# A change to a kernel

A Trainium2 kernel in Tile for eight cores. Each change is traced through the code before it is run; then its result is given, and at the end why.

## The inputs

From the reference program:

~~~python
D_MODEL = 1024
BATCH = 1
SEQ = 256
DEPTH = 1
EPS = 1e-6
PLE_DIM = 256
ATTN_HEADS = 16
HEAD_DIM = 64
ATTN_WIDTH = ATTN_HEADS * HEAD_DIM
MOBA_BLOCK = 256
MOBA_TOPK = 3
Q_CHUNK = 32
SSM_INNER = 2 * D_MODEL
SSM_HEADDIM = 64
SSM_HEADS = SSM_INNER // SSM_HEADDIM
SSM_GROUPS = 4
SSM_STATE = 128
SSM_CONV = 4
SSM_CHUNK = 128
CONV_DIM = SSM_INNER + 2 * SSM_GROUPS * SSM_STATE
DT_MIN = 0.001
DT_MAX = 0.1
D_FF = -(-8 * D_MODEL // (3 * 256)) * 256
IN_SPLITS = (ATTN_WIDTH, ATTN_WIDTH, ATTN_WIDTH, SSM_INNER, CONV_DIM, SSM_HEADS, D_MODEL, D_MODEL)
IN_DIM = sum(IN_SPLITS)
IN_OFFSETS = tuple(np.cumsum(IN_SPLITS)[:-1].tolist())
kernel_name = "hybrid_moba_mamba2_gated_block"
_drawn_inputs = setup_float32
def setup_float32(seed: int = 0) -> dict:
    key = jax.random.key(0)
    ks = jax.random.split(key, 24)
    f32 = jnp.float32
    def normal(k, shape, scale):
        return jax.random.normal(k, shape, f32) * scale
    def gain(k, shape):
        return 1.0 + 0.02 * jax.random.normal(k, shape, f32)
    dt0 = jnp.exp(jax.random.uniform(ks[9], (DEPTH, SSM_HEADS), f32, math.log(DT_MIN), math.log(DT_MAX)))
    return {
        "x": normal(ks[0], (BATCH, SEQ, D_MODEL), 1.0),
        "p": normal(ks[1], (DEPTH, BATCH, SEQ, PLE_DIM), 1.0),
        "ln1_g": gain(ks[2], (DEPTH, D_MODEL)),
        "w_in": normal(ks[3], (DEPTH, D_MODEL, IN_DIM), D_MODEL ** -0.5),
        "q_norm_g": gain(ks[4], (DEPTH, HEAD_DIM)),
        "k_norm_g": gain(ks[5], (DEPTH, HEAD_DIM)),
        "w_o_attn": normal(ks[6], (DEPTH, ATTN_WIDTH, D_MODEL), ATTN_WIDTH ** -0.5),
        "conv_w": normal(ks[7], (DEPTH, SSM_CONV, CONV_DIM), SSM_CONV ** -0.5),
        "conv_b": normal(ks[8], (DEPTH, CONV_DIM), 0.02),
        "dt_bias": dt0 + jnp.log(-jnp.expm1(-dt0)),
        "a_log": jnp.log(jax.random.uniform(ks[10], (DEPTH, SSM_HEADS), f32, 1.0, 16.0)),
        "d_skip": gain(ks[11], (DEPTH, SSM_HEADS)),
        "ssm_norm_g": gain(ks[12], (DEPTH, SSM_INNER)),
        "w_o_ssm": normal(ks[13], (DEPTH, SSM_INNER, D_MODEL), SSM_INNER ** -0.5),
        "w_out": normal(ks[14], (DEPTH, D_MODEL, D_MODEL), D_MODEL ** -0.5),
        "ln2_g": gain(ks[15], (DEPTH, D_MODEL)),
        "w_gate_up": normal(ks[16], (DEPTH, D_MODEL, 2 * D_FF), D_MODEL ** -0.5),
        "w_down": normal(ks[17], (DEPTH, D_FF, D_MODEL), D_FF ** -0.5),
        "ln3_g": gain(ks[18], (DEPTH, D_MODEL)),
        "w_ple_gate": normal(ks[19], (DEPTH, D_MODEL, D_MODEL), D_MODEL ** -0.5),
        "w_ple_proj": normal(ks[20], (DEPTH, PLE_DIM, D_MODEL), PLE_DIM ** -0.5),
    }
def setup_float32(seed=0):
    import zlib
    import numpy as np
    out = dict(_drawn_inputs(seed))
    spreads = {}
    factors = {'ln1_g': 3.549,
     'q_norm_g': 8.0,
     'k_norm_g': 8.0,
     'conv_b': 4.29,
     'd_skip': 7.98,
     'ssm_norm_g': 6.063,
     'ln2_g': 4.598,
     'ln3_g': 8.0}
    for name, (base, spread) in spreads.items():
        noise = np.random.default_rng([zlib.crc32(name.encode()), seed]).standard_normal(out[name].shape)
        drawn = base * np.exp(spread * noise) if base else spread * noise
        out[name] = __import__('jax').numpy.asarray(drawn.astype(out[name].dtype))
    for name, factor in factors.items():
        out[name] = (out[name] * factor).astype(out[name].dtype)
    return out
def setup_inputs():
    return {k: jnp.asarray(v).astype(jnp.bfloat16) for k, v in setup_float32(0).items()}
~~~

## The kernel

This version passes the check below.

~~~python
import contextlib
import concourse.bass as bass
from concourse import mybir
BF = mybir.dt.bfloat16
FH = mybir.dt.float16
F32 = mybir.dt.float32
AF = mybir.ActivationFunctionType
OP = mybir.AluOpType
AX = mybir.AxisListType
NEG = -1.0e30
EPS = 1e-6
SH = ("core_a", "core_b", "hbm")
def input_shard_spec():
    return {
        "w_o_attn": (None, SH, None),
        "w_o_ssm": (None, SH, None),
        "w_down": (None, SH, None),
        "dt_bias": (None, SH),
        "a_log": (None, SH),
        "d_skip": (None, SH),
        "ssm_norm_g": (None, SH),
    }
def kernel(tc, ins, outs):
    nc = tc.nc
    G = [list(range(8))]
    out = outs[0][0]
    x = ins["x"][0]
    V, S, P, T = nc.vector, nc.scalar, nc.gpsimd, nc.tensor
    D = nc.sync
    pid = D.partition_id()
    with (
        tc.sbuf_pool(name="sb", bufs=1) as pool,
        tc.tile_pool(name="ps", bufs=8, space=bass.MemoryType.PSUM) as pp,
        contextlib.ExitStack() as stk,
    ):
        def sb(shape, dt, name):
            return pool.tile(shape, dt, name=name)
        nps = [0]
        def psum(shape, dt=F32):
            nps[0] += 1
            return pp.tile(shape, dt, name=f"p{nps[0]}", tag="b")
        def bc(ap, axis, n):
            a = ap.unsqueeze(axis)
            shp = list(a.shape)
            shp[axis] = n
            return a.to_broadcast(shp)
        def table(name):
            return S.preload_act_table_set(name)
        def after(later, earlier, kind=mybir.DependencyClass.NoSync):
            li = getattr(later, "ins", later)
            ei = getattr(earlier, "ins", earlier)
            tc.add_manual_dep(li, ei.name, mybir.DependencyInfo(kind, mybir.DependencyReason.DATA), reason="order")
        table("natural_log_exp_and_others")
        xt = sb([128, 2, 1024], BF, "xt")
        xv = x.rearrange("(c p) d -> p c d", p=128)
        for c in range(2):
            S.dma_start(out=xt[:, c, :], in_=xv[:, c, :])
        stg = sb([8, 128], BF, "stg")
        S.dma_start(out=stg[:], in_=ins["ln1_g"][0].rearrange("(a c) -> a c", c=128))
        wi = ins["w_in"][0].rearrange("(k p) n -> p k n", p=128)
        def loadw(name, off, n):
            t = sb([128, 8, n], BF, name)
            D.dma_start(out=t[:], in_=wi[:, :, bass.ds(off, n)])
            return t
        wdt = loadw("wdt", pid * 4 + 8192, 4)
        wx = loadw("wx", pid * 256 + 5120, 256)
        grp = pid // 2
        cst = sb([4, 4, 128], BF, "cst")
        cw = ins["conv_w"][0]
        D.dma_start(out=cst[:, 0:2, :].rearrange("k i c -> k (i c)"), in_=cw[:, bass.ds(pid * 256, 256)])
        D.dma_start(out=cst[:, 2:4, :], in_=cw[:, 2048:3072].rearrange("k (b c) -> k b c", b=2)[:, :, bass.ds(grp * 128, 128)])
        cbr = sb([1, 4, 128], BF, "cbr")
        cb = ins["conv_b"]
        D.dma_start(out=cbr[:, 0:2, :].rearrange("o a b -> o (a b)"), in_=cb[:, bass.ds(pid * 256, 256)])
        D.dma_start(out=cbr[:, 2:4, :], in_=cb[:, 2048:3072].rearrange("k (b c) -> k b c", b=2)[:, :, bass.ds(grp * 128, 128)])
        wB = loadw("wB", grp * 128 + 7168, 128)
        wC = loadw("wC", grp * 128 + 7680, 128)
        wz = loadw("wz", pid * 256 + 3072, 256)
        wq = loadw("wq", pid * 128, 128)
        wk = loadw("wk", pid * 128 + 1024, 128)
        wos = sb([128, 2, 1024], BF, "wos")
        D.dma_start(out=wos[:], in_=ins["w_o_ssm"][0].rearrange("(a p) n -> p a n", p=128))
        wv = loadw("wv", pid * 128 + 2048, 128)
        wg = loadw("wg", pid * 256 + 8224, 256)
        xrow = sb([32, 1024], BF, "xrow")
        D.dma_start(out=xrow[:], in_=x[bass.ds(pid * 32, 32), :])
        prow = sb([32, 256], BF, "prow")
        D.dma_start(out=prow[:], in_=ins["p"][0, 0][bass.ds(pid * 32, 32), :])
        woa = sb([128, 1024], BF, "woa")
        D.dma_start(out=woa[:], in_=ins["w_o_attn"][0])
        wout = sb([128, 8, 1024], BF, "wout")
        wov = ins["w_out"][0].rearrange("(k p) n -> p k n", p=128)
        for q in range(4):
            D.dma_start(out=wout[:, 2 * q:2 * q + 2, :], in_=wov[:, 2 * q:2 * q + 2, :])
        wgu = sb([128, 8, 2, 352], BF, "wgu")
        guv = ins["w_gate_up"][0].rearrange("(k p) (u n) -> p k u n", p=128, u=2)
        idf = sb([128, 128], F32, "idf")
        P.memset(idf[:], 1.0)
        P.affine_select(out=idf[:], in_=idf[:], compare_op=OP.is_equal, fill=0.0, base=0, pattern=[[-1, 128]], channel_multiplier=1)
        row = sb([1, 16], BF, "row")
        P.dma_start(out=row[:, 0:4], in_=ins["a_log"][:])
        P.dma_start(out=row[:, 4:8], in_=ins["dt_bias"][:])
        stq = sb([2, 128], BF, "stq")
        P.dma_start(out=stq[0:1, :].rearrange("o (j d) -> o j d", j=2), in_=bc(ins["q_norm_g"][:], 1, 2))
        P.dma_start(out=stq[1:2, :].rearrange("o (j d) -> o j d", j=2), in_=bc(ins["k_norm_g"][:], 1, 2))
        dcol = sb([4, 1], BF, "dcol")
        P.dma_start(out=dcol[:], in_=ins["d_skip"][0].unsqueeze(1))
        stg2 = sb([18, 128], BF, "stg2")
        P.dma_start(out=stg2[16:18, :], in_=ins["ssm_norm_g"][0].rearrange("(a c) -> a c", c=128))
        P.dma_start(out=stg2[0:8, :], in_=ins["ln2_g"][0].rearrange("(a c) -> a c", c=128))
        P.dma_start(out=stg2[8:16, :], in_=ins["ln3_g"][0].rearrange("(a c) -> a c", c=128))
        trih = sb([128, 128], FH, "trih")
        P.memset(trih[:], 1.0)
        P.affine_select(out=trih[:], in_=trih[:], compare_op=OP.is_ge, fill=0.0, base=0, pattern=[[1, 128]], channel_multiplier=-1)
        truh = sb([128, 128], FH, "truh")
        P.memset(truh[:], 1.0)
        P.affine_select(out=truh[:], in_=truh[:], compare_op=OP.is_gt, fill=0.0, base=0, pattern=[[-1, 128]], channel_multiplier=1)
        msQ = sb([128, 128], BF, "msQ")
        P.memset(msQ[:], 0.0)
        P.affine_select(out=msQ[:], in_=msQ[:], compare_op=OP.is_ge, fill=NEG, base=0, pattern=[[-1, 128]], channel_multiplier=1)
        sel = sb([4, 256], BF, "sel")
        P.memset(sel[:], 1.0)
        P.affine_select(out=sel[:], in_=sel[:], compare_op=OP.is_ge, fill=0.0, base=0, pattern=[[1, 256]], channel_multiplier=-64)
        P.affine_select(out=sel[:], in_=sel[:], compare_op=OP.is_ge, fill=0.0, base=63, pattern=[[-1, 256]], channel_multiplier=64)
        mhalf = sb([128, 1], F32, "mhalf")
        P.memset(mhalf[:], -0.5)
        ES = mybir.EngineType
        stk.enter_context(tc.manual_schedule(engines={ES.PE, ES.Activation, ES.DVE}))
        ones = sb([128, 512], BF, "ones")
        V.memset(ones[:], 1.0)
        eps = sb([128, 1], F32, "eps")
        V.memset(eps[:], EPS)
        half = sb([1, 256], BF, "half")
        V.memset(half[:], 0.5)
        raw = sb([128, 260], FH, "raw")
        V.memset(raw[:, 0:3], 0.0)
        blk = sb([128, 128], BF, "blk")
        V.memset(blk[:], 0.0)
        V.memset(blk[0:64, 0:64], 1.0)
        V.memset(blk[64:128, 64:128], 1.0)
        def warm(n):
            pw = psum([128, 512])
            for _ in range(n):
                T.matmul(pw[:], lhsT=ones[:, 0:128], rhs=ones[:], start=True, stop=True)
        def rsqrt(dst, src, n):
            S.activation(dst, src, AF.Ln, scale=1.0 / n, bias=eps[0:dst.shape[0], :])
            return S.activation(dst, dst, AF.Exp, scale=-0.5)
        warm(9)
        junk = sb([128, 2, 1024], BF, "junk")
        ssx = [sb([128, 2], F32, f"ssx{c}") for c in range(2)]
        rsx = [sb([128, 1], F32, f"rsx{c}") for c in range(2)]
        def sumsq(c):
            n = 576 if c == 0 else 384
            S.activation(junk[:, c, 0:n], xt[:, c, 0:n], AF.Square, accum_out=ssx[c][:, 0:1])
            V.scalar_tensor_tensor(junk[:, c, n:1024], xt[:, c, n:1024], 1.0, xt[:, c, n:1024], op0=OP.mult, op1=OP.mult, accum_out=ssx[c][:, 1:2])
        def rstd(c):
            V.tensor_tensor(rsx[c][:], ssx[c][:, 0:1], ssx[c][:, 1:2], op=OP.add)
            rsqrt(rsx[c][:], rsx[c][:], 1024)
        idb = sb([128, 128], BF, "idb")
        idh = sb([128, 128], FH, "idh")
        V.tensor_copy(idb[:], idf[:])
        V.tensor_copy(idh[:], idf[:])
        sumsq(0)
        rstd(0)
        prm = sb([128, 8], F32, "prm")
        sumsq(1)
        hT = sb([128, 8, 256], FH, "hT")
        dgr = [sb([128, 128], FH, f"dgr{c}") for c in range(2)]
        pts = []
        def xpose(c):
            for lo, hi in ((0, 4), (4, 5), (5, 8)):
                pt = psum([128, hi - lo, 128])
                pts.append(pt)
                for a in range(lo, hi):
                    T.matmul(pt[:, a - lo, :], lhsT=xt[:, c, 128 * a:128 * a + 128], rhs=dgr[c][:], start=True, stop=True)
        def hmul(c):
            t = slice(128 * c, 128 * c + 128)
            V.tensor_tensor(hT[:, 0:4, t], pts[3 * c][:], bc(prm[:, 0:4], 2, 128), op=OP.mult)
            V.tensor_scalar(hT[:, 4, t], pts[3 * c + 1][:, 0, :], prm[:, 4:5], None, op0=OP.mult)
            for a in range(5, 8):
                S.activation(hT[:, a, t], pts[3 * c + 2][:, a - 5, :], AF.Copy, scale=prm[:, a:a + 1])
        V.tensor_scalar(dgr[0][:], idh[:], rsx[0][:], None, op0=OP.mult)
        xpose(0)
        pst = psum([128, 8], BF)
        T.transpose(pst[:], stg[:], idb[0:8, 0:8])
        rstd(1)
        V.tensor_copy(prm[:], pst[:])
        S.activation(dgr[1][:], idh[:], AF.Copy, scale=rsx[1][:])
        hmul(0)
        xpose(1)
        hmul(1)
        warm(1)
        def projT(dst, w, c0, n=128, ks=range(8)):
            for k in ks:
                T.matmul(dst, lhsT=w[:, k, c0:c0 + n], rhs=hT[:, k, :], start=(k == 0), stop=(k == 7))
        pcw = psum([128, 26], BF)
        for i in range(4):
            T.transpose(pcw[:, 4 * i:4 * i + 4], cst[:, i, :], idb[0:4, 0:4])
        T.transpose(pcw[:, 16:18], stq[:], idb[0:2, 0:2])
        for i in range(4):
            T.transpose(pcw[:, 18 + 2 * i:19 + 2 * i], cbr[:, i, :], idb[0:1, 0:1])
        pdt = psum([128, 16])
        T.matmul(pdt[:, 8:16], lhsT=ones[0:1, 0:128], rhs=row[:, 0:8], start=True, stop=True)
        for c in range(2):
            for k in range(8):
                T.matmul(pdt[:, 4 * c:4 * c + 4], lhsT=hT[:, k, 128 * c:128 * c + 128], rhs=wdt[:, k, :], start=(k == 0), stop=False)
            T.matmul(pdt[:, 4 * c:4 * c + 4], lhsT=ones[0:1, 0:128], rhs=row[:, 4:8], start=False, stop=True)
        cwh = sb([128, 26], F32, "cwh")
        V.tensor_scalar(cwh[:, 0:16], pcw[:, 0:16], 0.5, None, op0=OP.mult)
        for i in range(18, 26, 2):
            V.tensor_scalar(cwh[:, i:i + 1], pcw[:, i:i + 1], 0.5, None, op0=OP.mult)
        gq = sb([128, 2], F32, "gq")
        V.tensor_scalar(gq[:, 0:1], pcw[:, 16:17], 0.125, None, op0=OP.mult)
        V.tensor_copy(gq[:, 1:2], pcw[:, 17:18])
        dgt = sb([128, 4, 128], FH, "dgt")
        def dtap(i, e):
            if e is V:
                V.tensor_scalar(dgt[:, i, :], idh[:], cwh[:, 12 + i:13 + i], None, op0=OP.mult)
            else:
                S.activation(dgt[:, i, :], idh[:], AF.Copy, scale=cwh[:, 12 + i:13 + i])
        dtap(0, S)
        dtap(1, S)
        dtap(2, V)
        dtr = sb([128, 16], F32, "dtr")
        V.tensor_copy(dtr[:], pdt[:])
        dtn = sb([128, 8], F32, "dtn")
        V.scalar_tensor_tensor(dtn[:], dtr[:, 0:8], -1.0, dtr[:, 0:8], op0=OP.mult, op1=OP.min)
        eA = sb([128, 4], F32, "eA")
        S.activation(eA[:], dtr[:, 8:12], AF.Exp)
        S.activation(dtn[:], dtn[:], AF.Exp)
        S.activation(dtn[:], dtn[:], AF.Ln, bias=1.0)
        dtap(3, V)
        dts = sb([128, 8], F32, "dts")
        V.scalar_tensor_tensor(dts[:], dtr[:, 0:8], 0.0, dtn[:], op0=OP.max, op1=OP.add)
        av = sb([128, 8], F32, "av")
        V.scalar_tensor_tensor(av[:].rearrange("p (c h) -> p c h", c=2), dts[:].rearrange("p (c h) -> p c h", c=2), -1.0, bc(eA[:], 1, 2), op0=OP.mult, op1=OP.mult)
        V.tensor_scalar(av[:], av[:], -60000.0, None, op0=OP.max)
        ah = sb([128, 8], FH, "ah")
        V.tensor_copy(ah[:], av[:])
        dA = sb([128, 8, 128], FH, "dA")
        for i in range(3, 8):
            P.tensor_scalar(dA[:, i, :], truh[:], av[:, i:i + 1], None, op0=OP.mult)
        def dA_act(i):
            S.activation(dA[:, i, :], truh[:], AF.Copy, scale=av[:, i:i + 1])
        u = [sb([128, 2, 256], F32, f"u{i}") for i in range(2)]
        pcv = []
        def tap0(i):
            S.activation(u[i // 2][:, i % 2, :], pcv[i][:], AF.Identity, scale=cwh[:, 4 * i + 3:4 * i + 4], bias=cwh[:, 18 + 2 * i:19 + 2 * i])
        def taps(i):
            for k in (2, 1, 0):
                d = 3 - k
                o = u[i // 2][:, i % 2, d:256]
                V.scalar_tensor_tensor(o, pcv[i][:, 0:256 - d], cwh[:, 4 * i + k:4 * i + k + 1], o, op0=OP.mult, op1=OP.add)
        for w, c0 in ((wx, 0), (wx, 128), (wB, 0), (wC, 0)):
            pcv.append(psum([128, 256]))
            projT(pcv[-1][:], w, c0)
        tap0(0)
        dA_act(0)
        dA_act(1)
        tap0(1)
        dA_act(2)
        tap0(2)
        table("exp_and_others")
        S.copy(raw[:, 3:259], pcv[3][:])
        taps(0)
        taps(1)
        taps(2)
        dec = sb([128, 2, 4, 128], BF, "dec")
        pR = []
        def decay(c):
            pR.append(psum([128, 4, 128]))
            for h in range(4):
                T.matmul(pR[c][:, h, :], lhsT=dA[:, 4 * c + h, :], rhs=trih[:], start=True, stop=True)
        xc = sb([128, 4, 256], BF, "xc")
        ths = [sb([128, 2, 256], F32, f"th{i}") for i in range(3)]
        def tanh(src, sc, th):
            S.activation(th, src, AF.Tanh, scale=sc)
        def glu(src, dst, th):
            V.scalar_tensor_tensor(dst, th, 1.0, src, op0=OP.add, op1=OP.mult)
        tanh(u[0][:], 1.0, ths[0][:])
        decay(0)
        pE = psum([128, 280])
        T.matmul(pE[:, 276:280], lhsT=truh[:], rhs=ah[:, 0:4], start=True, stop=True)
        for h in range(4):
            o = 64 * (h % 2)
            T.matmul(pE[o:o + 64, 128 * (h // 2):128 * (h // 2) + 128], lhsT=ah[:, 4 + h:5 + h].to_broadcast([128, 64]), rhs=trih[:], start=True, stop=True)
        for j in range(2):
            T.matmul(pE[:, 256 + j:257 + j], lhsT=sel[:, 128 * j:128 * j + 128], rhs=dcol[:], start=True, stop=True)
        T.matmul(pE[:, 258:276], lhsT=stg2[:], rhs=idb[0:18, 0:18], start=True, stop=True)
        pz = psum([128, 2, 256])
        projT(pz[:, 0, :], wz, 0)
        pu = psum([128, 256])
        T.matmul(pu[:], lhsT=cbr[0:1, 3, :], rhs=half[:], start=True, stop=False)
        for k in range(4):
            T.matmul(pu[:], lhsT=dgt[:, k, :], rhs=raw[:, k:k + 256], start=False, stop=(k == 3))
        decay(1)
        projT(pz[:, 1, :], wz, 128)
        glu(u[0][:], xc[:, 0:2, :], ths[0][:])
        tanh(u[1][:, 0, :], 1.0, ths[1][:, 0, :])
        tanh(pu[:], 1.0, ths[1][:, 1, :])
        glu(u[1][:, 0, :], xc[:, 2, :], ths[1][:, 0, :])
        glu(pu[:], xc[:, 3, :], ths[1][:, 1, :])
        small = sb([128, 20], F32, "small")
        V.tensor_copy(small[:], pE[:, 256:276])
        dsk, prm2 = small[:, 0:2], small[:, 2:20]
        dgd = sb([128, 2, 128], BF, "dgd")
        for j in range(2):
            V.tensor_scalar(dgd[:, j, :], idb[:], dsk[:, j:j + 1], None, op0=OP.mult)
        S.activation(dec[:, 0, :, :], pR[0][:], AF.Exp)
        S.activation(dec[:, 1, :, :], pR[1][:], AF.Exp)
        dtw = sb([128, 4], F32, "dtw")
        S.activation(dtw[:], pE[:, 276:280], AF.Exp)
        pxt = psum([128, 2, 256], BF)
        for c in range(2):
            for i in range(2):
                T.transpose(pxt[:, c, 128 * i:128 * i + 128], xc[:, i, 128 * c:128 * c + 128], idb[:])
        pcb = psum([128, 3, 128])
        BT, CT = xc[:, 2, :], xc[:, 3, :]
        for n, (s0, l0) in enumerate(((0, 0), (1, 1), (0, 1))):
            T.matmul(pcb[:, n, :], lhsT=BT[:, 128 * s0:128 * s0 + 128], rhs=CT[:, 128 * l0:128 * l0 + 128], start=True, stop=True)
        pqk = psum([128, 2, 256])
        projT(pqk[:, 0, :], wq, 0)
        projT(pqk[:, 1, :], wk, 0)
        wosg = sb([128, 2, 1024], BF, "wosg")
        for i, j in ((0, 0), (1, 0), (0, 512)):
            P.tensor_scalar(wosg[:, i, j:j + 512], wos[:, i, j:j + 512], prm2[:, 16 + i:17 + i], None, op0=OP.mult)
        E1 = sb([128, 2, 128], F32, "E1")
        S.activation(E1[:].rearrange("p a b -> p (a b)"), pE[:, 0:256], AF.Exp)
        cbs = sb([128, 3, 128], BF, "cbs")
        V.tensor_tensor(cbs[:, 0:2, :], pcb[:, 0:2, :], bc(trih[:], 1, 2), op=OP.mult)
        tanh(pz[:], 0.5, ths[2][:])
        S.copy(cbs[:, 2, :], pcb[:, 2, :])
        table("natural_log_exp_and_others")
        S.activation(wosg[:, 1, 512:1024], wos[:, 1, 512:1024], AF.Copy, scale=prm2[:, 17:18])
        gm = sb([128, 2, 4, 128], BF, "gm")
        for c in range(2):
            V.tensor_tensor(gm[:, c, :, :], dec[:, c, :, :], bc(cbs[:, c, :], 1, 4), op=OP.mult)
        xdt = sb([128, 2, 4, 64], BF, "xdt")
        V.tensor_tensor(xdt[:].rearrange("p c h d -> p (c h) d"), pxt[:].rearrange("p c (h d) -> p (c h) d", d=64), bc(dts[:], 2, 64), op=OP.mult)
        V.tensor_tensor(dtw[:], dtw[:], dts[:, 0:4], op=OP.mult)
        xdw = sb([128, 4, 64], BF, "xdw")
        V.tensor_tensor(xdw[:], pxt[:, 0, :].rearrange("p (h d) -> p h d", d=64), bc(dtw[:], 2, 64), op=OP.mult)
        sz = u[0]
        glu(pz[:], sz[:], ths[2][:])
        sqk = sb([128, 2, 256], BF, "sqk")
        S.activation(sqk[:], pqk[:], AF.Square)
        pvv = psum([128, 2, 128])
        pms = psum([128, 2, 256])
        pyo = psum([128, 2, 128])
        pyd = psum([128, 2, 256])
        def proj_v(c):
            for k in range(8):
                T.matmul(pvv[:, c, :], lhsT=hT[:, k, 128 * c:128 * c + 128], rhs=wv[:, k, :], start=(k == 0), stop=(k == 7))
        proj_v(0)
        for j in range(2):
            T.matmul(pyd[:, j, :], lhsT=dgd[:, j, :], rhs=xc[:, j, :], start=(j == 0), stop=False, skip_group_check=True)
        for c in range(2):
            for h in range(4):
                o = 64 * (h % 2)
                T.matmul(pyd[o:o + 64, h // 2, 128 * c:128 * c + 128], lhsT=xdt[:, c, h, :], rhs=gm[:, c, h, :], start=False, stop=True, skip_group_check=True)
        T.matmul(pms[:], lhsT=blk[:], rhs=sqk[:], start=True, stop=True)
        for j in range(2):
            T.matmul(pyo[:, j, :], lhsT=xdw[:, 2 * j:2 * j + 2, :], rhs=cbs[:, 2, :], start=True, stop=True)
        proj_v(1)
        pg = [psum([128, 256])]
        projT(pg[0][:], wg, 0, ks=range(0, 4))
        rqk = sb([128, 2, 256], F32, "rqk")
        rsqrt(rqk[:], pms[:], 64)
        yz = sb([128, 2, 256], BF, "yz")
        V.scalar_tensor_tensor(yz[:, :, 0:128], pyd[:, :, 0:128], 0.5, sz[:, :, 0:128], op0=OP.mult, op1=OP.mult)
        y1 = sb([128, 2, 128], F32, "y1")
        V.tensor_tensor(y1[:], pyo[:], E1[:], op=OP.mult)
        V.tensor_tensor(y1[:], y1[:], pyd[:, :, 128:256], op=OP.add)
        V.scalar_tensor_tensor(yz[:, :, 128:256], y1[:], 0.5, sz[:, :, 128:256], op0=OP.mult, op1=OP.mult)
        qk = sb([128, 2, 256], FH, "qk")
        for i in range(2):
            V.scalar_tensor_tensor(qk[:, i, :], pqk[:, i, :], gq[:, i:i + 1], rqk[:, i, :], op0=OP.mult, op1=OP.mult)
        vt = sb([128, 2, 128], BF, "vt")
        S.copy(vt[:], pvv[:])
        pS = [None, None]
        pm = [sb([128, 2, 256], FH, f"pm{h}") for h in range(2)]
        smx = [sb([128, 2], F32, f"smx{h}") for h in range(2)]
        ssm = [sb([128, 2], F32, f"ssm{h}") for h in range(2)]
        dgs = sb([128, 2, 2, 128], FH, "dgs")
        PT = sb([128, 2, 3, 128], FH, "PT")
        att = sb([128, 256], BF, "att")
        def scores():
            for h in range(2):
                o = 64 * h
                pS[h] = psum([128, 384])
                for c in range(2):
                    n, b0 = 128 * (c + 1), 128 * c
                    T.matmul(pS[h][:, b0:b0 + n], lhsT=qk[o:o + 64, 0, 128 * c:128 * c + 128], rhs=qk[o:o + 64, 1, 0:n], start=(c == 0), stop=False, skip_group_check=True)
            for h in range(2):
                for c in range(2):
                    T.matmul(pS[h][:, 256 * c:256 * c + 128], lhsT=idb[:], rhs=msQ[:], start=False, stop=True, skip_group_check=True)
        def rowmax(h):
            for c in range(2):
                n, b0 = 128 * (c + 1), 128 * c
                V.tensor_reduce(smx[h][:, c:c + 1], pS[h][:, b0:b0 + n], axis=AX.X, op=OP.max, negate=True)
        def rowexp(h):
            for c in range(2):
                n, b0 = 128 * (c + 1), 128 * c
                S.activation(pm[h][:, c, 0:n], pS[h][:, b0:b0 + n], AF.Exp, bias=smx[h][:, c:c + 1], accum_out=ssm[h][:, c:c + 1])
        def diags(h):
            V.reciprocal(ssm[h][:], ssm[h][:])
            for c in range(2):
                V.tensor_scalar(dgs[:, h, c, :], idh[:], ssm[h][:, c:c + 1], None, op0=OP.mult)
        def probs(h):
            p = psum([128, 3, 128])
            for n, (c, kc) in enumerate(((0, 0), (1, 0), (1, 1))):
                T.matmul(p[:, n, :], lhsT=pm[h][:, c, 128 * kc:128 * kc + 128], rhs=dgs[:, h, c, :], start=True, stop=True)
            S.copy(PT[:, h, :, :], p[:])
        sg = sb([128, 8, 2, 32], FH, "sg")
        rg = sb([128, 8, 2, 32], FH, "rg")
        gc = sb([128, 2, 256], F32, "gc")
        sqy = sb([128, 2, 256], BF, "sqy")
        P.tensor_tensor(sqy[:], yz[:], yz[:], op=OP.mult)
        def rowproj(dst, mm, vs, hooks={}):
            for b in range(4):
                po = [psum([128, 2, 256])] if b < 3 else [psum([128, 1, 256]) for _ in range(2)]
                for q in range(2):
                    mm(po[q] if b == 3 else po[0], 0 if b == 3 else q, 2 * b + q)
                for i, t in enumerate(po):
                    w = 2 // len(po)
                    a = 2 * b + i * w
                    d = dst[a // 4] if len(dst) == 2 else dst[0]
                    a = a % 4 if len(dst) == 2 else a
                    (V.tensor_copy if (b, i) in vs else S.copy)(d[:, :, a:a + w, :].rearrange("p s a t -> p a s t"), t[:].rearrange("p a (s t) -> p a s t", t=32))
                for f in hooks.get(b, ()):
                    f()
        sB = sb([128, 8, 9, 32], BF, "sB")
        rB = sb([128, 8, 9, 32], BF, "rB")
        sa = [sb([128, 8, 4, 32], BF, f"sa{i}") for i in range(2)]
        ra = [sb([128, 8, 4, 32], BF, f"ra{i}") for i in range(2)]
        def mm_b(po, q, a):
            for j in range(2):
                T.matmul(po[:, q, :], lhsT=wosg[:, j, 128 * a:128 * a + 128], rhs=yz[:, j, :], start=(j == 0), stop=(j == 1))
        def mm_a(po, q, a):
            T.matmul(po[:, q, :], lhsT=woa[:, 128 * a:128 * a + 128], rhs=att[:], start=True, stop=True)
        lastB = []
        def put_ss():
            pss = psum([128, 256])
            for j in range(2):
                T.matmul(pss[:], lhsT=ones[:, 0:128], rhs=sqy[:, j, :], start=(j == 0), stop=(j == 1))
            lastB.append(V.tensor_copy(sB[:, :, 8, :], pss[:].rearrange("p (s t) -> p s t", t=32)))
        flat = "p r a t -> p r (a t)"
        with tc.collective(replica_groups=G, shared_outs=[rB[:], ra[0][:], ra[1][:], rg[:]], sems=4) as cc:
            rowproj([sB], mm_b, ((0, 0), (2, 0), (3, 0)), {0: [scores, lambda: rowmax(0)], 1: [lambda: rowexp(0), lambda: rowmax(1), lambda: rowexp(1)], 2: [lambda: diags(0), lambda: diags(1), put_ss]})
            incB = cc.remote_dma_broadcast_einops(rB[:].rearrange(flat), sB[:].rearrange(flat), remote_sem=cc.sems[0], rearrange="R p S f -> S p R f")
            projT(pg[0][:], wg, 0, ks=range(4, 8))
            probs(0)
            probs(1)
            V.tensor_scalar(gc[:, 0, :], pg[0][:], -80.0, None, op0=OP.max)
            pg.append(psum([128, 256]))
            projT(pg[1][:], wg, 128, ks=range(0, 4))
            pat = psum([128, 256])
            for h in range(2):
                o = 64 * h
                T.matmul(pat[o:o + 64, :], lhsT=vt[:, 0, o:o + 64], rhs=PT[:, h, 0:2, :], start=True, stop=False, skip_group_check=True)
                T.matmul(pat[o:o + 64, 128:256], lhsT=vt[:, 1, o:o + 64], rhs=PT[:, h, 2, :], start=False, stop=True, skip_group_check=True)
            S.copy(att[:], pat[:])
            S.activation(gc[:, 0, :], gc[:, 0, :], AF.Exp, scale=-1.0)
            projT(pg[1][:], wg, 128, ks=range(4, 8))
            inca = []
            def send_a(i):
                inca.append(cc.remote_dma_broadcast_einops(ra[i][:].rearrange(flat), sa[i][:].rearrange(flat), remote_sem=cc.sems[1 + i], rearrange="R p S f -> S p R f"))
            S.activation(gc[:, 0, :], gc[:, 0, :], AF.Ln, bias=1.0)
            V.tensor_scalar(gc[:, 1, :], pg[1][:], -80.0, None, op0=OP.max)
            S.activation(gc[:, 1, :], gc[:, 1, :], AF.Exp, scale=-1.0)
            rowproj(sa, mm_a, ((0, 0), (3, 0), (3, 1)), {1: [lambda: send_a(0)]})
            send_a(1)
            S.activation(gc[:, 1, :], gc[:, 1, :], AF.Ln, bias=1.0)
            cc.wait_inc(cc.sems[0], incB, acquire=[rB[:]])
            rsg = sb([128, 4, 32], F32, "rsg")
            rbp = rB[:, :, 8, :].rearrange("p (g e) t -> p g e t", e=2)
            V.tensor_tensor(rsg[:], rbp[:, :, 0, :], rbp[:, :, 1, :], op=OP.add)
            S.activation(rsg[:], rsg[:], AF.Ln, scale=1.0 / 512, bias=eps[:])
            rsb = sb([128, 4, 32], BF, "rsb")
            S.activation(rsb[:], rsg[:], AF.Exp, scale=-0.5)
            trg = S.activation(sg[:].rearrange("p s i t -> p i s t"), gc[:].rearrange("p i (s t) -> p i s t", t=32), AF.Exp, scale=-1.0)
            incg = cc.remote_dma_broadcast_einops(rg[:].rearrange(flat), sg[:].rearrange(flat), remote_sem=cc.sems[3], rearrange="R p S f -> S p R f")
            for i in range(2):
                cc.wait_inc(cc.sems[1 + i], inca[i], acquire=[ra[i][:]])
            cc.wait_inc(cc.sems[3], incg, acquire=[rg[:]])
        pxr = psum([128, 8, 32], BF)
        for a in range(8):
            T.transpose(pxr[:, a, :], xrow[:, 128 * a:128 * a + 128], idb[0:32, 0:32])
        x0 = sb([128, 8, 32], F32, "x0")
        V.tensor_copy(x0[:], pxr[:])
        ppr = psum([128, 2, 32], BF)
        for a in range(2):
            T.transpose(ppr[:, a, :], prow[:, 128 * a:128 * a + 128], idb[0:32, 0:32])
        pT = sb([128, 2, 32], BF, "pT")
        V.tensor_copy(pT[:], ppr[:])
        def late(t, dst, src, tr):
            i = D.dma_start(out=dst, in_=src)
            after(i, tr, mybir.DependencyClass.Sync)
        wpg = sb([128, 8, 1024], BF, "wpg")
        wpv = ins["w_ple_gate"][0].rearrange("(k p) n -> p k n", p=128)
        for (q, u), tr in (((0, 0), lastB[0]), ((1, 0), trg), ((0, 1), trg), ((1, 1), trg)):
            late(wgu, wgu[:, 4 * q:4 * q + 4, u, :], guv[:, 4 * q:4 * q + 4, u, bass.ds(pid * 352, 352)], tr)
        wd = sb([128, 3, 1024], BF, "wd")
        dv = ins["w_down"][0]
        late(wd, wd[0:96, 2, :], dv[256:352, :], trg)
        warm(6)
        rn = sb([128, 8, 8, 32], BF, "rn")
        pya = [psum([128, 128]) for _ in range(2)]
        pyb = psum([128, 256])
        def sum_a(q):
            for r in range(8):
                T.matmul(pya[q][:], lhsT=idb[:], rhs=ra[q][:, r, :, :], start=(r == 0), stop=(r == 7))
        sum_a(0)
        for r in range(0, 8, 2):
            V.tensor_tensor(rn[:, r:r + 2, :, :], rB[:, r:r + 2, 0:8, :], rsb[:, r // 2, :].unsqueeze(1).unsqueeze(1).to_broadcast([128, 2, 8, 32]), op=OP.mult)
            for q in range(2):
                T.matmul(pyb[:], lhsT=idb[:], rhs=rn[:, r + q, :, :], start=(r + q == 0), stop=(r + q == 7))
        sum_a(1)
        m1 = sb([128, 8, 32], F32, "m1")
        m2 = sb([128, 8, 32], F32, "m2")
        mT = sb([128, 8, 32], BF, "mT")
        def gated(dst, src, lo, n):
            V.tensor_tensor(dst.rearrange("p (r i) t -> p r (i t)", i=2), src.rearrange("p (r f) -> p r f", f=64), rg[:, lo:lo + n, :, :].rearrange("p r i t -> p r (i t)"), op=OP.mult)
        gated(m1[:, 0:4, :], pya[0][:], 0, 2)
        gated(m2[:], pyb[:], 4, 4)
        V.tensor_tensor(mT[:, 0:4, :], m1[:, 0:4, :], m2[:, 0:4, :], op=OP.add)
        gated(m1[:, 4:8, :], pya[1][:], 2, 2)
        V.tensor_tensor(mT[:, 4:8, :], m1[:, 4:8, :], m2[:, 4:8, :], op=OP.add)
        px1 = psum([128, 8, 32])
        for k in range(8):
            for a in range(8):
                T.matmul(px1[:, a, :], lhsT=wout[:, k, 128 * a:128 * a + 128], rhs=mT[:, k, :], start=(k == 0 and a == 0), stop=(k == 7), skip_group_check=True)
        x1b = [sb([128, 4, 32], BF, f"x1b{i}") for i in range(2)]
        x1 = sb([128, 8, 32], F32, "x1")
        xa = [sb([128, 8, 4, 32], BF, f"xa{i}") for i in range(2)]
        ra1 = sb([128, 8, 32], F32, "ra1")
        with tc.collective(replica_groups=G, shared_outs=[xa[0][:], xa[1][:], ra1[:]], sems=3) as cc:
            incx = []
            for i in range(2):
                h4 = slice(4 * i, 4 * i + 4)
                V.tensor_tensor(x1b[i][:], px1[:, h4, :], x0[:, h4, :], op=OP.add)
                incx.append(cc.remote_dma_broadcast_einops(xa[i][:].rearrange(flat), x1b[i][:].rearrange("p a t -> p (a t)"), remote_sem=cc.sems[i], repeat="R p f -> S p R f"))
            trx = V.tensor_tensor(x1[:], px1[:], x0[:], op=OP.add)
            sq1 = sb([128, 8, 32], BF, "sq1")
            S.activation(sq1[:], x1[:], AF.Square)
            warm(3)
            ps1 = psum([128, 32])
            for a in range(8):
                T.matmul(ps1[:], lhsT=ones[:, 0:128], rhs=sq1[:, a, :], start=(a == 0), stop=(a == 7))
            r1 = sb([128, 32], F32, "r1")
            trH = rsqrt(r1[:], ps1[:], 1024)
            table("exp_and_others")
            incr = cc.remote_dma_broadcast_einops(ra1[:], r1[:], remote_sem=cc.sems[2], repeat="R p f -> S p R f")
            for i in range(2):
                cc.wait_inc(cc.sems[i], incx[i], acquire=[xa[i][:]])
            cc.wait_inc(cc.sems[2], incr, acquire=[ra1[:]])
        late(wd, wd[:, 0, :], dv[0:128, :], trx)
        late(wd, wd[:, 1, :], dv[128:256, :], trH)
        for q in range(4):
            late(wpg, wpg[:, 2 * q:2 * q + 2, :], wpv[:, 2 * q:2 * q + 2, :], trH)
        wpp = sb([128, 2, 1024], BF, "wpp")
        late(wpp, wpp[:], ins["w_ple_proj"][0].rearrange("(k p) n -> p k n", p=128), trH)
        for k in range(8):
            V.tensor_scalar(wgu[:, k, :, :], wgu[:, k, :, :], prm2[:, k:k + 1], None, op0=OP.mult)
        warm(2)
        hid = sb([128, 3, 256], BF, "hid")
        R = ra1[:].rearrange("p r t -> p (r t)")
        def plefold(k):
            V.tensor_scalar(wpg[:, k, :], wpg[:, k, :], prm2[:, 8 + k:9 + k], None, op0=OP.mult)
        def plefold_act(k):
            S.activation(wpg[:, k, :], wpg[:, k, :], AF.Copy, scale=prm2[:, 8 + k:9 + k])
        for j in range(3):
            n = 128 if j < 2 else 96
            pgu = []
            for u in range(2):
                pgu.append(psum([128, 256]))
                for k in range(8):
                    T.matmul(pgu[u][0:n, :], lhsT=wgu[:, k, u, 128 * j:128 * j + n], rhs=xa[k // 4][:, :, k % 4, :], start=(k == 0), stop=(k == 7))
            gr = sb([128, 256], F32, f"gr{j}")
            V.tensor_tensor(gr[0:n, :], pgu[0][0:n, :], R[0:n, :], op=OP.mult)
            tg = sb([128, 256], F32, f"tg{j}")
            S.activation(tg[0:n, :], gr[0:n, :], AF.Tanh, scale=0.5)
            if j == 1:
                plefold_act(0)
            if j == 2:
                plefold_act(5)
                plefold(1)
            V.scalar_tensor_tensor(gr[0:n, :], tg[0:n, :], 1.0, gr[0:n, :], op0=OP.add, op1=OP.mult)
            ur = sb([128, 256], F32, f"ur{j}")
            V.tensor_tensor(ur[0:n, :], pgu[1][0:n, :], R[0:n, :], op=OP.mult)
            V.scalar_tensor_tensor(hid[0:n, j, :], gr[0:n, :], 0.5, ur[0:n, :], op0=OP.mult, op1=OP.mult)
        for k in range(2, 5):
            plefold(k)
        sD = [sb([128, 8, 4, 32], BF, f"sD{i}") for i in range(2)]
        rD = [sb([128, 8, 4, 32], BF, f"rD{i}") for i in range(2)]
        pod = [psum([128, 2, 256]) for _ in range(3)] + [psum([128, 1, 256]) for _ in range(2)]
        incD = []
        with tc.collective(replica_groups=G, shared_outs=[rD[0][:], rD[1][:]], sems=2) as cc:
            for js in ((0, 1), (2,)):
                for a in range(8):
                    t = pod[a // 2] if a < 6 else pod[a - 3]
                    q = a % 2 if a < 6 else 0
                    for j in js:
                        n = 128 if j < 2 else 96
                        T.matmul(t[:, q, :], lhsT=wd[0:n, j, 128 * a:128 * a + 128], rhs=hid[0:n, j, :], start=(j == 0 and q == 0), stop=(j == 2), skip_group_check=True)
                    if js[0] == 2 and (a % 2 == 1 or a == 6):
                        lo, w = (a - 1, 2) if a < 6 else (a, 1)
                        (V.tensor_copy if a in (1, 6, 7) else S.copy)(sD[lo // 4][:, :, lo % 4:lo % 4 + w, :].rearrange("p s a t -> p a s t"), t[:].rearrange("p a (s t) -> p a s t", t=32))
                    if js[0] == 2 and a in (3, 7):
                        i = a // 4
                        incD.append(cc.remote_dma_broadcast_einops(rD[i][:].rearrange(flat), sD[i][:].rearrange(flat), remote_sem=cc.sems[i], rearrange="R p S f -> S p R f"))
            for i in range(2):
                cc.wait_inc(cc.sems[i], incD[i], acquire=[rD[i][:]])
        for k in range(6, 8):
            plefold(k)
        warm(4)
        ppj = psum([128, 256])
        for k in range(2):
            for j in range(4):
                T.matmul(ppj[32 * j:32 * j + 32, :], lhsT=pT[:, k, :], rhs=wpp[:, k, 256 * j:256 * j + 256], start=(k == 0), stop=(k == 1), tile_position=(0, 32 * j))
        warm(1)
        pdn = [psum([128, 128]) for _ in range(2)]
        x2b = sb([128, 8, 32], BF, "x2b")
        sq2 = sb([128, 8, 32], BF, "sq2")
        for q in range(2):
            h4 = slice(4 * q, 4 * q + 4)
            for r in range(8):
                T.matmul(pdn[q][:], lhsT=idb[:], rhs=rD[q][:, r, :, :], start=(r == 0), stop=(r == 7))
            V.tensor_tensor(x2b[:, h4, :].rearrange("p a t -> p (a t)"), x1[:, h4, :].rearrange("p a t -> p (a t)"), pdn[q][:], op=OP.add)
        S.activation(sq2[:, 0:4, :], x2b[:, 0:4, :], AF.Square)
        V.tensor_tensor(sq2[:, 4:8, :], x2b[:, 4:8, :], x2b[:, 4:8, :], op=OP.mult)
        pgt = psum([128, 256])
        def gate(ks):
            for k in ks:
                for j in range(4):
                    T.matmul(pgt[32 * j:32 * j + 32, :], lhsT=x2b[:, k, :], rhs=wpg[:, k, 256 * j:256 * j + 256], start=(k == 0), stop=(k == 7), tile_position=(0, 32 * j))
        gate(range(0, 5))
        ps2 = psum([128, 1])
        for k in range(8):
            for j in range(4):
                T.matmul(ps2[32 * j:32 * j + 32, :], lhsT=sq2[:, k, :], rhs=ones[:, 0:1], start=(k == 0), stop=(k == 7), tile_position=(0, 32 * j))
        r2 = sb([128, 1], F32, "r2")
        pj2 = sb([128, 256], F32, "pj2")
        V.tensor_scalar(pj2[:], ppj[:], 0.5, None, op0=OP.mult)
        V.tensor_scalar(r2[:], ps2[:], 4.0 / 1024, 4.0 * EPS, op0=OP.mult, op1=OP.add)
        P.tensor_tensor(r2[:], r2[:], mhalf[:, 0:1], op=OP.pow)
        gate(range(5, 8))
        pxt2 = psum([128, 256])
        for a in range(8):
            j, q = a // 2, a % 2
            T.matmul(pxt2[32 * j:32 * j + 32, 128 * q:128 * q + 128], lhsT=x2b[:, a, :], rhs=idb[:], start=True, stop=True, tile_position=(0, 32 * j))
        tg3 = sb([128, 256], F32, "tg3")
        S.activation(tg3[:], pgt[:], AF.Tanh, scale=r2[:, 0:1])
        V.scalar_tensor_tensor(tg3[:], tg3[:], 1.0, pj2[:], op0=OP.add, op1=OP.mult)
        fo = sb([128, 256], BF, "fo")
        V.tensor_tensor(fo[:], tg3[:], pxt2[:], op=OP.add)
        fa = [rB[:, :, 0:8, :].rearrange(flat), rn[:].rearrange(flat)]
        hp = [slice(64 * i, 64 * i + 64) for i in range(2)]
        with tc.collective(replica_groups=G, shared_outs=[fa[i][hp[i], :, :] for i in range(2)], sems=2) as cc:
            inc = [cc.remote_dma_broadcast_einops(fa[i][hp[i], :, :], fo[hp[i], :], remote_sem=cc.sems[i], repeat="R p f -> S p R f") for i in range(2)]
            for i in range(2):
                cc.wait_inc(cc.sems[i], inc[i], acquire=[fa[i][hp[i], :, :]])
        ov = out.rearrange("(r t) (j c) -> j t r c", t=32, c=256)
        for j in range(4):
            (D if j % 2 == 0 else S).dma_start(out=ov[j], in_=fa[j // 2][32 * j:32 * j + 32, :, :])
~~~

## The check

Each version is built for the chip and then run in the instruction-level simulator with its race detector on. The run must end, and the outputs must be finite and agree with the reference within bounds. A version can fail by a data race, a semaphore race, a deadlock, NaN or inf, wrong values, a read of memory that it has not written, or a refusal by the build. The simulator fills memory that was never written with NaN and refuses most reads of bytes that still belong to an earlier tile. Tile gives a tile its slot at its first write; tiles of one tag take their slots in the order in which the code first writes them, while other ready work may be reordered; a deadlock over slots is found when the kernel is built.

## Change 1, to the kernel above

~~~diff
--- before.py
+++ after.py
@@ -445,7 +445,12 @@
                 T.matmul(pss[:], lhsT=ones[:, 0:128], rhs=sqy[:, j, :], start=(j == 0), stop=(j == 1))
             lastB.append(V.tensor_copy(sB[:, :, 8, :], pss[:].rearrange("p (s t) -> p s t", t=32)))
         flat = "p r a t -> p r (a t)"
-        with tc.collective(replica_groups=G, shared_outs=[rB[:], ra[0][:], ra[1][:], rg[:]], sems=4) as cc:
+        xa = [sb([128, 8, 4, 32], BF, f"xa{i}") for i in range(2)]
+        ra1 = sb([128, 8, 32], F32, "rr1")
+        rD = [sb([128, 8, 4, 32], BF, f"rD{i}") for i in range(2)]
+        one = contextlib.ExitStack()
+        cc = one.enter_context(tc.collective(replica_groups=G, shared_outs=[rB[:], ra[0][:], ra[1][:], rg[:], xa[0][:], xa[1][:], ra1[:], rD[0][:], rD[1][:]], sems=9))
+        with contextlib.nullcontext():
             rowproj([sB], mm_b, ((0, 0), (2, 0), (3, 0)), {0: [scores, lambda: rowmax(0)], 1: [lambda: rowexp(0), lambda: rowmax(1), lambda: rowexp(1)], 2: [lambda: diags(0), lambda: diags(1), put_ss]})
             incB = cc.remote_dma_broadcast_einops(rB[:].rearrange(flat), sB[:].rearrange(flat), remote_sem=cc.sems[0], rearrange="R p S f -> S p R f")
             projT(pg[0][:], wg, 0, ks=range(4, 8))
@@ -532,14 +537,12 @@
                 T.matmul(px1[:, a, :], lhsT=wout[:, k, 128 * a:128 * a + 128], rhs=mT[:, k, :], start=(k == 0 and a == 0), stop=(k == 7), skip_group_check=True)
         x1b = [sb([128, 4, 32], BF, f"x1b{i}") for i in range(2)]
         x1 = sb([128, 8, 32], F32, "x1")
-        xa = [sb([128, 8, 4, 32], BF, f"xa{i}") for i in range(2)]
-        ra1 = sb([128, 8, 32], F32, "ra1")
-        with tc.collective(replica_groups=G, shared_outs=[xa[0][:], xa[1][:], ra1[:]], sems=3) as cc:
+        with contextlib.nullcontext():
             incx = []
             for i in range(2):
                 h4 = slice(4 * i, 4 * i + 4)
                 V.tensor_tensor(x1b[i][:], px1[:, h4, :], x0[:, h4, :], op=OP.add)
-                incx.append(cc.remote_dma_broadcast_einops(xa[i][:].rearrange(flat), x1b[i][:].rearrange("p a t -> p (a t)"), remote_sem=cc.sems[i], repeat="R p f -> S p R f"))
+                incx.append(cc.remote_dma_broadcast_einops(xa[i][:].rearrange(flat), x1b[i][:].rearrange("p a t -> p (a t)"), remote_sem=cc.sems[4 + i], repeat="R p f -> S p R f"))
             trx = V.tensor_tensor(x1[:], px1[:], x0[:], op=OP.add)
             sq1 = sb([128, 8, 32], BF, "sq1")
             S.activation(sq1[:], x1[:], AF.Square)
@@ -550,10 +553,10 @@
             r1 = sb([128, 32], F32, "r1")
             trH = rsqrt(r1[:], ps1[:], 1024)
             table("exp_and_others")
-            incr = cc.remote_dma_broadcast_einops(ra1[:], r1[:], remote_sem=cc.sems[2], repeat="R p f -> S p R f")
+            incr = cc.remote_dma_broadcast_einops(ra1[:], r1[:], remote_sem=cc.sems[6], repeat="R p f -> S p R f")
             for i in range(2):
-                cc.wait_inc(cc.sems[i], incx[i], acquire=[xa[i][:]])
-            cc.wait_inc(cc.sems[2], incr, acquire=[ra1[:]])
+                cc.wait_inc(cc.sems[4 + i], incx[i], acquire=[xa[i][:]])
+            cc.wait_inc(cc.sems[6], incr, acquire=[ra1[:]])
         late(wd, wd[:, 0, :], dv[0:128, :], trx)
         late(wd, wd[:, 1, :], dv[128:256, :], trH)
         for q in range(4):
@@ -592,10 +595,9 @@
         for k in range(2, 5):
             plefold(k)
         sD = [sb([128, 8, 4, 32], BF, f"sD{i}") for i in range(2)]
-        rD = [sb([128, 8, 4, 32], BF, f"rD{i}") for i in range(2)]
         pod = [psum([128, 2, 256]) for _ in range(3)] + [psum([128, 1, 256]) for _ in range(2)]
         incD = []
-        with tc.collective(replica_groups=G, shared_outs=[rD[0][:], rD[1][:]], sems=2) as cc:
+        with contextlib.nullcontext():
             for js in ((0, 1), (2,)):
                 for a in range(8):
                     t = pod[a // 2] if a < 6 else pod[a - 3]
@@ -608,9 +610,10 @@
                         (V.tensor_copy if a in (1, 6, 7) else S.copy)(sD[lo // 4][:, :, lo % 4:lo % 4 + w, :].rearrange("p s a t -> p a s t"), t[:].rearrange("p a (s t) -> p a s t", t=32))
                     if js[0] == 2 and a in (3, 7):
                         i = a // 4
-                        incD.append(cc.remote_dma_broadcast_einops(rD[i][:].rearrange(flat), sD[i][:].rearrange(flat), remote_sem=cc.sems[i], rearrange="R p S f -> S p R f"))
+                        incD.append(cc.remote_dma_broadcast_einops(rD[i][:].rearrange(flat), sD[i][:].rearrange(flat), remote_sem=cc.sems[7 + i], rearrange="R p S f -> S p R f"))
             for i in range(2):
-                cc.wait_inc(cc.sems[i], incD[i], acquire=[rD[i][:]])
+                cc.wait_inc(cc.sems[7 + i], incD[i], acquire=[rD[i][:]])
+        one.close()
         for k in range(6, 8):
             plefold(k)
         warm(4)
~~~

### Trace

1. The hunks, in order.
   - Hunk 1 moves the creation of `xa[0..1]`, `ra1` and `rD[0..1]` ahead of the first exchange, and gives `ra1` the tile name `"rr1"` instead of `"ra1"`. It opens one collective through `one.enter_context(...)` with nine `shared_outs` and `sems=9`. The old `with` becomes `contextlib.nullcontext()`.
   - Hunk 2 drops the second collective and the old `xa` and `ra1` tiles. The `xa` sends go from `sems[i]` to `sems[4 + i]`.
   - Hunk 3 moves the `ra1` send to `sems[6]` and the three waits to `sems[4 + i]` and `sems[6]`.
   - Hunk 4 drops the old `rD` tiles and the third collective.
   - Hunk 5 moves the `rD` sends and waits to `sems[7 + i]` and adds `one.close()` after the waits. The fourth collective, over `fa`, is untouched.
   - No PSUM tile, matmul or shape changes.

2. Python names. Is `cc` bound wherever it is used? `cc = one.enter_context(...)` binds it, and `nullcontext()` has no `as cc`, so nothing rebinds it until the final `with ... as cc`. `send_a` looks up `cc` when it is called, in the hook at b=1 and then directly, both well before the final rebinding. `contextlib` is imported. `flat` is defined above the new lines. `xa`, `ra1` and `rD` have no use before their new place, and no later line rebinds them. This closes.

3. Semaphore indices. The sends use 0 (`incB`), 1 and 2 (`send_a(0)`, `send_a(1)` through `1 + i`), 3 (`incg`), 4 and 5 (`incx`), 6 (`incr`), 7 and 8 (`incD`). That is nine distinct values against `sems=9`, with a highest index of 8. Each wait names the same index with its own increment: `sems[0], incB`; `sems[1 + i], inca[i]`; `sems[3], incg`; `sems[4 + i], incx[i]`; `sems[6], incr`; `sems[7 + i], incD[i]`. For i=0 and i=1 of `incD` the send at a=3 gives i=0 and `sems[7]`, and the send at a=7 gives i=1 and `sems[8]`. No semaphore of this collective carries two of these exchanges, so no wait in it can be filled by another exchange's increments. The Trainium skill's DMA page warns about two DMAs in flight sharing one semaphore; that situation does not arise here between two of these exchanges. Nine at once fits in the 256 on the core, of which some are reserved.

4. The tile rename. Why `"rr1"`? `ra = [sb([128, 8, 4, 32], BF, f"ra{i}") ...]` already makes a tile named `"ra1"`. In the earlier version the second `"ra1"` was created after `ra[1]` had served its purpose. Now both are in `shared_outs` together, in a pool with `bufs=1`; one shared name could have meant one slot needed twice at one entry. The new name `"rr1"` occurs nowhere else, and `"xa0"`, `"xa1"`, `"rD0"`, `"rD1"` also occur once each. The question about a slot cycle closes with the string `"rr1"`.

5. Space. If `ra1` used to share the 2048 bytes of `ra[1]`, the pool grows by 8·32·4 = 1024 bytes per partition. Adding the tiles in bytes gives these groups:
   - tiles up to `wgu`: 65344
   - constants, norm and `hT` up to `prm2`'s sources (through `dgd`, `dtw`): about 97600
   - through `xdw`: about 107070
   - through `sqy`: about 124000
   - with `sB`, `rB`, `sa`, `ra`: about 141400
   - with `wpg`, `wd` and the small ones: about 165850
   - through `r1`, with `rn`, `xa`, `rr1`: about 179800
   - with `wpp`, `hid`, the nine `gr`/`tg`/`ur`: about 194650
   - with `sD`, `rD` and the tail: about 206430

   The SBUF page gives about 208 KiB usable, so roughly 6.4 KB remains. Padding of the handful of 2- to 16-byte tiles costs a few hundred bytes. Early creation adds nothing further if every name has its own slot. Space closes.

6. Is a remote write able to land in bytes that a peer still uses? The second and third handshakes are gone, so the one at the new entry has to cover `xa`, `ra1` and `rD`. With their own names these tiles have no earlier owner. No instruction on any core writes or reads them before the sends: `xa` is first read by the gate-up matmuls, `ra1` through `R`, and `rD` by the `pdn` matmuls. A fast core that sends `rD` while a slow core still reads `xa` touches other bytes. So the removed ready signals protected only a reuse that no longer exists.

7. Are the received bytes ordered before their reads? `cc.wait_inc(cc.sems[4 + i], incx[i], acquire=[xa[i][:]])` precedes `rhs=xa[k // 4][:, :, k % 4, :]`. `acquire=[ra1[:]]` precedes the multiply by `R`. `acquire=[rD[i][:]]` precedes `rhs=rD[q][:, r, :, :]`. Must the collective be closed before such a read? The reads of `ra` and `rg`, and those of `xa` and `R`, are now inside the open collective. The first exchange already does this for `rB`: after `acquire=[rB[:]]`, `rbp` is read by a `tensor_tensor` within the block. The acquire is what names the written bytes, so the order rests on it and not on the exit.

8. Are the send sources stable? `sB`, `sa`, `sg`, `x1b`, `r1` and `sD` are each filled before their send and never rewritten: `x1b[i]` has one write, `r1` is finished by `rsqrt` before `incr`, and `sD[i]` is filled by a=1, 3 or a=5, 6, 7 before the send at a=3 or a=7. A later exit cannot expose an overwrite.

9. Can the widened scope hang? The waits in order are 0, then 1, 2, 3, then 4, 5, 6, then 7, 8. Every core runs the same order, and each wait's send precedes it in the code. The send of `xa` depends on `px1`, which depends on `ra`, `rB` and `rg`, all waited on earlier; the send of `rD` depends on `hid`, which needs `xa` and `ra1`. No wait needs a send that lies behind it. The `late(...)` loads now issue inside the scope, with Sync edges to `lastB[0]`, `trg`, `trx` and `trH`, each traced earlier. They are plain copies; the DMA page's hazard of transposes beside remote writes does not apply, as the only transposes are `T.transpose` on TensorE. Whether the builder limits local DMAs inside a collective is not printed.

10. The final exchange reuses `rB` and `rn`. Peers may write `fa[0]` only when the local reads of `rB` are over. `one.close()` comes before that entry, and the fourth collective still has its own `shared_outs` on those ranges, so its handshake still covers the reads in the `rn` loop and the `pyb` matmuls. `rB` being in the earlier collective's `shared_outs` as well is as it was, since that collective is closed first. The nesting also holds: `one` is opened after `manual_schedule` and closed before it.

11. PSUM order. The `psum()` calls run in the same sequence, with the same eight slots and the same consumers; the collective's removal takes no PSUM read or write with it. This closes.

12. Weighing. No fault was found. The riskiest access is the remote write into `xa` and `rD` with no fresh handshake; it is closed by the dedicated tiles listed in the new `shared_outs`, with `"rr1"` separating `ra1` from `ra[1]`. The residue is an unseen builder rule about work inside a long collective. The forecast is that the version passes.

Verdict before the run: it passes the check (chance of passing: 82 in 100).

### Result

The version passed the check.

## Why change 1 passed

A near version deadlocked:

~~~text
concourse.bass_interp.DeadlockException: Deadlock detected!
Tile ra1_569 (needed by I-573, InstRemoteDMABroadcastHostgenTriggerAnt from kernel.py::452) is waiting for a slot of tag 'ra1' (without tag= or offset=, a tile's tag is its name) of pool 'sb' (bufs=1); all of that tag's slots are held by ra1_566.
If the tiles on a line above must be live at the same time, raise bufs= for their tag or give some of them another tag.
Core 0, ins I-629, InstRemoteDMABroadcastHostgenTriggerAnt from kernel.py::455 deadlocked waiting for instruction I-573, InstRemoteDMABroadcastHostgenTriggerAnt from kernel.py::452 to complete in instruction I-629
[cut]
~~~

From that version to this one:

~~~diff
--- before.py
+++ after.py
@@ -447,5 +447,5 @@
         flat = "p r a t -> p r (a t)"
         xa = [sb([128, 8, 4, 32], BF, f"xa{i}") for i in range(2)]
-        ra1 = sb([128, 8, 32], F32, "ra1")
+        ra1 = sb([128, 8, 32], F32, "rr1")
         rD = [sb([128, 8, 4, 32], BF, f"rD{i}") for i in range(2)]
         one = contextlib.ExitStack()
~~~

The riskiest point is the tile name. `ra = [sb([128, 8, 4, 32], BF, f"ra{i}") for i in range(2)]` already creates a tile named `ra1`, and the pool has `bufs=1`. The message states the rule: without `tag=` or `offset=`, a tile's tag is its name. Two tiles named `ra1` therefore compete for one slot.

The passing kernel before the change shared that name safely. Its second collective was entered after `sum_a(1)`, the last read of `ra[1]`, so the slot could be handed on.

The merged `shared_outs` lists both `ra[1][:]` and `ra1[:]`, so its entry needs both at once. In the near version I-573, which fits `cc = one.enter_context(...)`, needs `ra1_569` while `ra1_566` holds the slot. `ra1_566` is `ra[1]`, the only other tile of that name. I-629, which fits the `incB` send, waits for I-573. `ra[1]` cannot be released before its exchange, which lies behind that entry. The name `"rr1"` gives the second tile its own tag and slot.

The rest holds too. The nine semaphore slots are distinct, and `acquire=` orders later accesses to the buffers it names. The receive tiles no longer share a tag with an earlier tile, so one entry serves all three exchanges.

The trace in hindsight. The forecast was right, and step 4 decided it: it saw that `"rr1"` separates two tiles that one entry needs together. The sums of step 5 hold on a recount: 123994 bytes through `sqy` and 206430 in all, which leaves about 6,400 of about 212,800 before padding. Space closes. Step 9 left open whether the builder limits local DMAs inside a long collective; for these loads the pass settles it in the build and simulator. A chip run is not run.

To carry over. When several collectives are merged into one, check every tile in the combined `shared_outs` for a name, and so a tag, shared with another listed tile: with `bufs=1` both cannot be live at the single entry.
